# A change to a kernel

A Trainium2 kernel in Tile. Each change is traced through the code before it is run; then its result is given, and at the end why.

## The inputs

From the reference program:

~~~python
D_MODEL = 1024
BATCH = 1
SEQ = 256
DEPTH = 1
CONV_CH = D_MODEL // 2
CONV_K = 31
CONV_GROUPS = 8
POOL_CH = D_MODEL // 2
POOL_WINDOWS = (2, 4, 8, 16)
N_POOL_GROUPS = len(POOL_WINDOWS)
POOL_GROUP_CH = POOL_CH // N_POOL_GROUPS
POOL_GROUP_OUT = D_MODEL // N_POOL_GROUPS
N_BRANCH = 2
COL_A_VAL = CONV_CH
COL_A_GATE = 2 * CONV_CH
COL_POOL = 2 * CONV_CH + POOL_CH
COL_GATE_A = COL_POOL + D_MODEL
IN_COLS = COL_POOL + N_BRANCH * D_MODEL
D_FF = ((8 * D_MODEL // 3 + 127) // 128) * 128
FFN_K = 3
ALPHA = (2.0 * DEPTH) ** 0.25
BETA = (8.0 * DEPTH) ** -0.25
LN_EPS = 1e-5
N_MOD = 6
DEPTH_2 = 2
N_MIXERS = 3
GDN_DK = 128
GDN_DV = 128
GDN_HEADS = D_MODEL // GDN_DK
GDN_CONV = 4
GDN_CHUNK = 64
GDN_QK = GDN_HEADS * GDN_DK
GDN_V = GDN_HEADS * GDN_DV
GDN_IN = 2 * GDN_QK + 2 * GDN_V + 2 * GDN_HEADS
MOBA_DH = 128
MOBA_HEADS = D_MODEL // MOBA_DH
MOBA_BLOCK = 256
MOBA_TOPK = 3
MOBA_QBLOCK = 16
ROPE_THETA = 500000.0
ROPE_DIMS = MOBA_DH // 4
RET_DK = 256
def setup_inputs(seed=0):
    out = dict(first_inputs(seed))
    for name, value in second_inputs(seed + 1).items():
        if name != "x":
            out[name + "_2"] = value
    return out
def setup_inputs(seed=0):
    import zlib
    import numpy as np
    out = dict(_drawn_inputs(seed))
    spreads = {}
    factors = {'b_ada': 8.0,
     'b_dw_a': 8.0,
     'ln_a_g': 8.0,
     'ln_a_b': 49.013,
     'pool_scale': 8.0,
     'b_dw_f': 8.0,
     'a_norm_g_2': 22.712}
    for name, (base, spread) in spreads.items():
        noise = np.random.default_rng([zlib.crc32(name.encode()), seed]).standard_normal(out[name].shape)
        drawn = base * np.exp(spread * noise) if base else spread * noise
        out[name] = jnp.asarray(drawn.astype(out[name].dtype))
    for name, factor in factors.items():
        out[name] = (out[name] * factor).astype(out[name].dtype)
    return out
~~~

## The kernel

This version passes the check below. Parts that the changes do not touch are left out, as marked.

~~~python
from contextlib import ExitStack
import numpy as np
import concourse.bass as bass
import concourse.tile as tile
from concourse import mybir
from concourse._compat import with_exitstack
F32 = mybir.dt.float32
F32R = mybir.dt.float32r
AF = mybir.ActivationFunctionType
OP = mybir.AluOpType
PSUM = bass.MemoryType.PSUM
S = 256
D = 1024
KT = D // 128
CONV_K = 31
POOL_WINDOWS = (2, 4, 8, 16)
ALPHA = 2.0 ** 0.25
ALPHA2 = 4.0 ** 0.25
DFF = 2816
FT = DFF // 128
# ... lines 21 to 24 left out
C_ID, C_U, C_US, C_NM, C_CS = 0, 128, 256, 384, 512
C_PW = C_CS + 512
C_W = C_PW + 3
C_BAND = C_W
C_ALL = C_BAND + 4 * 384
def const_table():
    t = np.zeros((128, C_ALL), np.float32)
    i = np.arange(128)
    t[:, C_ID:C_ID + 128] = np.eye(128)
    t[:, C_U:C_U + 128] = i[:, None] <= i[None, :]
    t[:, C_US:C_US + 128] = i[:, None] > i[None, :]
    t[:, C_NM:C_NM + 128] = np.where(i[None, :] >= i[:, None], 0.0, -BIG)
    p = np.arange(S)
    for g, w in enumerate(POOL_WINDOWS):
        band = (p[:, None] <= p[None, :]) & (p[:, None] > p[None, :] - w)
        band = band / np.minimum(p + 1, w)[None, :] - np.eye(S)
# ... lines 41 to 43 left out
    inv = np.power(np.float32(500000.0), -np.arange(16, dtype=np.float32) / np.float32(16))
    ang = np.arange(S, dtype=np.float32)[None, :] * inv.astype(np.float32)[:, None]
    co, si = np.cos(ang).astype(np.float32), np.sin(ang).astype(np.float32)
    t[0:16, C_CS:C_CS + 256] = co
    t[16:32, C_CS:C_CS + 256] = co
    t[0:16, C_CS + 256:C_CS + 512] = -si
# ... lines 50 to 62 stand in the diff
        self.subs = [Sub(self, i, axis) for i in range(2 if axis else 1)]
        self.loaded = False
class Sub:
    def __init__(self, chunk, i, axis):
        self.chunk, self.i, self.axis = chunk, i, axis
        self.split = self.done = False
class Stream:
    def __init__(self, nc, ctx, tc, chunks, R, H, LA):
        self.nc, self.ch, self.R, self.H, self.LA = nc, chunks, R, H, LA
        self.raw_p = ctx.enter_context(tc.tile_pool(name="raw", bufs=R))
        self.hi_p = ctx.enter_context(tc.tile_pool(name="whi", bufs=H))
        self.lo_p = ctx.enter_context(tc.tile_pool(name="wlo", bufs=H))
        self.subs = [u for c in chunks for u in c.subs]
        self.ssub = [(i, u) for i, u in enumerate(self.subs) if u.chunk.kind == "s"]
        self.raws = [c for c in chunks if c.kind != "d"]
        self.pos = self.nl = self.nr = self.ns = 0
        self.held = [0, 0]
# ... lines 80 to 84 left out
    def _load(self, c):
        if c.kind == "d":
            if c.side is None:
                c.view = self.wd.tile([128, 1024], F32, tag="wd", name="wd", bufs=4)
            else:
                c.view = self.slot(c.side, [128, 1024], F32, "wd")
            self.nc.sync.dma_start(c.view, c.parts[0][1])
        else:
            c.raw = self.raw_p.tile([128, 2048], F32, tag="raw", name="raw")
            c.view = c.raw[:, 0:c.a * c.b].rearrange("p (a b) -> p a b", a=c.a)
            for sl, src in c.parts:
                self.nc.sync.dma_start(c.view if sl is None else c.view[:, :, sl], src)
        c.loaded = True
    def _split(self, u):
        c = u.chunk
        na, nb = c.a, c.b
        raw = c.view
# ... lines 102 to 104 left out
        elif u.axis == "k":
# ... lines 106 to 151 left out
class Side:
    def __init__(self):
        self.tasks = []
    def add(self, gen):
        self.tasks.append([gen, 1])
    def tick(self):
        for t in list(self.tasks):
            t[1] -= 1
            if t[1] <= 0:
                try:
                    t[1] = next(t[0]) or 1
                except StopIteration:
                    self.tasks.remove(t)
# ... lines 165 to 167 left out
class HL:
    def __init__(self, pairs, per):
        self.pairs, self.per = pairs, per
    def _at(self, w, kt, n):
        t = self.pairs[kt // self.per][w]
        i = kt % self.per
        return t[:, i, :] if n == 1 else t[:, i:i + n, :]
    def h(self, kt, n=1):
        return self._at(0, kt, n)
    def l(self, kt, n=1):
        return self._at(1, kt, n)
@with_exitstack
def model_kernel(ctx, tc, a, R=3, H=6, LA=4):
    nc = tc.nc
    v_, s_, g_, t_ = nc.vector, nc.scalar, nc.gpsimd, nc.tensor
# ... lines 183 to 186 left out
    def add(kind, w, r0, nk, c0, n, axis=None):
        chunks.append(Chunk([(None, wsrc(w, r0, nk, c0, n))], nk, n, kind, axis))
    def add_T(w, c0, kind="s"):
        add(kind, w, 0, KT, c0, 256, "n")
    def add_N(w, nchunk, kind="s"):
        for j in range(nchunk):
            add(kind, w, j * 256, 2, 0, D, "k")
    def add_N512(w, c0, c1, kind="f"):
        for kk in range(2):
            chunks.append(Chunk([(slice(0, 256), wsrc(w, kk * 512, 4, c0, 256)),
                                 (slice(256, 512), wsrc(w, kk * 512, 4, c1, 256))] if c1 != c0 + 256 else
                                [(None, wsrc(w, kk * 512, 4, c0, 512))], 4, 512, kind, "k"))
    w_ada, w_in = a["w_ada"][0], a["w_in"][0]
    def ffn_chunks(w13, w2):
        add_N512(w13, 0, DFF)
        for j in range(1, 11):
            add_T(w13, j * 256)
            add_T(w13, DFF + j * 256)
        add_N(w2, 11)
    for j in range(6, 14):
        add_T(w_in, j * 256, "f")
    chunks.append(Chunk([(None, a["w_pool"][0].rearrange("g p n -> p g n"))], 4, 256, "f", "k"))
    for j in range(2):
        add("f", a["w_pw_a"][0], 0, 4, j * 512, 512, "n")
    for j in range(8):
        add("d", a["w_out"][0], j * 128, 1, 0, D)
        chunks[-1].parts = [(None, a["w_out"][0][j * 128:(j + 1) * 128, :])]
        chunks[-1].side = None if j < 4 else j % 2
    ffn_chunks(a["w_up"][0], a["w_down"][0])
# ... lines 216 to 227 stand in the diff
    add_N512(bq, 2 * D, 2 * D + 256)
    for j in range(4):
        add_T(bq, j * 256)
        add_T(bq, D + j * 256)
    add_N512(bq, 2 * D + 512, 2 * D + 768, "s")
    add_N(a["b_w_out_2"][0], 4)
    ffn_chunks(a["f_w13_2"][1], a["f_w2_2"][1])
    const = ctx.enter_context(tc.tile_pool(name="const", bufs=1))
    xp = ctx.enter_context(tc.tile_pool(name="xp", bufs=1))
    gbp = ctx.enter_context(tc.tile_pool(name="gbp", bufs=1))
    hhp = ctx.enter_context(tc.tile_pool(name="hhp", bufs=1))
    sm = ctx.enter_context(tc.tile_pool(name="sm", bufs=4))
    psA = ctx.enter_context(tc.tile_pool(name="psA", bufs=4, space=PSUM))
    psB = ctx.enter_context(tc.tile_pool(name="psB", bufs=4, space=PSUM))
    def bank_a(name="acc"):
        return psA.tile([128, 512], F32, tag="acc", name=name)
    def bank_b(name="pb"):
        return psB.tile([128, 512], F32, tag="pb", name=name)
    ct = const.tile([128, C_W], F32, name="ct")
    cT = const.tile([128, 8], F32, name="cT")
    x = xp.tile([128, 2, D], F32, name="x")
    ident = ct[:, C_ID:C_ID + 128]
    U = ct[:, C_U:C_U + 128]
    US = ct[:, C_US:C_US + 128]
# ... lines 252 to 258 stand in the diff
    b_adaT = cols[:, 0:48]
    b_dwaT = cols[:, 48:52]
    lnagT = cols[:, 52:56]
    lnabT = cols[:, 56:60]
    pscT = cols[:, 60:68]
# ... lines 264 to 270 left out
    side = Side()
    tick = side.tick
    GB = {}
    def load_gb(key, gsrc, bsrc):
        gt = gbp.tile([128, D], F32, tag="g", name="gt")
        bt = gbp.tile([128, D], F32, tag="b", name="bt")
# ... lines 277 to 279 left out
    ROW = {}
    def fold(acc, w, k):
        if k == 0:
            v_.tensor_scalar(acc, w, cT[:, 0:1], None, op0=OP.mult)
        else:
            v_.scalar_tensor_tensor(acc, w, cT[:, k:k + 1], acc, OP.mult, OP.add)
    def ada_cols(acc, n, t, plus):
        pb = bank_b("mod")
# ... lines 288 to 293 left out
    def ada_row_start(m, pool):
        ROW[m] = pool.tile([128, D], F32, tag="row", name="row", bufs=1)
        nc.sync.dma_start(ROW[m], a["b_ada"][0][m * D:(m + 1) * D].partition_broadcast(128))
    def ada_row(acc, m, c0, n):
        pb = bank_b("row")
# ... lines 299 to 304 left out
    def ln_stats(y):
        st = sm.tile([128, 2, 6], F32, tag="st", name="st")
# ... lines 307 to 311 left out
    def h_tiles():
        X = HL([(hhp.tile([128, KT, 256], F32R, tag="hh", name="hh"),
                 hhp.tile([128, KT, 256], F32R, tag="hl", name="hl"))], KT)
        X.f = hhp.tile([128, KT, 256], F32, tag="hf", name="hf")
        return X
    def hl_write(dh, dl, src):
        s_.activation(dh, src, AF.Copy)
        v_.tensor_sub(dl, src, dh.bitcast(F32))
    def to_T(src, half, X, mod=None):
        ts = slice(half * 128, (half + 1) * 128)
        for b in range(2):
            pb = bank_b("tp")
            for i in range(4):
                kt = b * 4 + i
                t_.transpose(pb[:, i * 128:(i + 1) * 128], src[:, kt * 128:(kt + 1) * 128], ident)
            p3 = pb.rearrange("p (k t) -> p k t", k=4)
            if mod is None:
                s_.activation(X.f[:, b * 4:b * 4 + 4, ts], p3, AF.Copy)
                continue
            for i in range(4):
                kt = b * 4 + i
                sc, sh = (modT[:, m + kt:m + kt + 1] for m in mod)
                if b:
                    v_.tensor_scalar(X.f[:, kt, ts], p3[:, i, :], sc, sh, OP.mult, OP.add)
                else:
                    s_.activation(X.f[:, kt, ts], p3[:, i, :], AF.Identity, scale=sc, bias=sh)
    def split_X(X, half):
        ts = slice(half * 128, (half + 1) * 128)
# ... lines 340 to 353 left out
    def pair_T(X, f32=False):
        pb = bank_b()
# ... lines 356 to 365 left out
    def mm_N(out, wh, wl, X, kt, half, first, last):
        ts = slice(half * 128, (half + 1) * 128)
        lh, ll = X.h(kt)[:, ts], X.l(kt)[:, ts]
        t_.matmul(out, lh, wh, start=first, stop=False)
        t_.matmul(out, lh, wl, start=False, stop=False)
        t_.matmul(out, ll, wh, start=False, stop=last)
    def stage_N(X, nk, tail, part1, part2, f32=False, before=None, drain=True, early=None):
        acc = [[bank_a() for _ in range(2)] for _ in range(2)]
# ... lines 374 to 392 left out
        if drain:
            side.drain()
        held = [None] * tail
# ... lines 396 to 428 left out
    def group_N512(X, mid, evict):
        us = []
        accs = [bank_a("n0"), bank_a("n1")]
        for half in range(2):
            ts = slice(half * 128, (half + 1) * 128)
# ... lines 434 to 467 left out
    def res_part1(half, b, acc, gb, alpha, row=None, pool=None):
        xs = x[:, half, :]
        if b == 0:
            RS[half] = sm.tile([128, 2, 6], F32, tag="st", name="st")
        sl = slice(b * 512, (b + 1) * 512)
        src = acc
        if row is not None:
            src = pool.tile([128, 512], F32, tag="gm", name="gm", bufs=2)
            v_.tensor_mul(src, acc, row[:, sl])
        v_.scalar_tensor_tensor(xs[:, sl], xs[:, sl], alpha, src, OP.mult, OP.add)
        v_.bn_stats(RS[half][:, b, :], xs[:, sl])
        if b == 1:
            mv = sm.tile([128, 4], F32, tag="mv", name="mv")
            v_.bn_aggr(mv[:, 0:2], RS[half])
            mean, rstd = rstd_of(mv)
            ln_affine(half, gb, mean, rstd)
    with tc.tile_pool(name="blk1", bufs=1) as b1:
        with tc.tile_pool(name="pro", bufs=1) as pro:
# ... lines 486 to 508 left out
                t = W.raw_p.tile([128, 8, 256], F32, tag="raw", name="adak")
# ... lines 510 to 533 left out
            hF = hhp.tile([128, KT, 256], F32, tag="hf", name="hF")
# ... lines 535 to 546 left out
            st = {}
# ... lines 548 to 636 left out
            def p2(pb):
                return pb.rearrange("p (i t) -> p i t", i=2)
# ... lines 639 to 737 left out
            class MG:
                def __getitem__(self, i):
                    p, k, ts = i
                    return mg[k // 4][p, k % 4, ts]
            X = h_tiles()
# ... lines 743 to 751 left out
            def up2(half):
                side.drain()
                to_T(st[half], half, X, (32, 24))
            mid = stage_N(MG(), 8, 8, up1, up2, f32=True, drain=False, early=EARLY)
# ... lines 756 to 763 left out
        with tc.tile_pool(name="ff", bufs=2) as ff, tc.tile_pool(name="fh", bufs=1) as fp:
# ... lines 765 to 775 left out
            def up_first():
# ... lines 777 to 785 left out
                o0, o1 = otile(0), otile(1)
# ... lines 787 to 789 left out
            def row_gen():
# ... lines 791 to 799 left out
                for j in range(4):
                    ac = b1.tile([128, 512], F32, tag="ada", name="acc", bufs=4)
                    for i in range(2):
                        t = ld.pop(2 * j + i)
                        for k in range(4):
                            kk = i * 4 + k
# ... lines 806 to 833 left out
            X = h_tiles()
            side.add(row)
            mid = stage_N(f, FT, 4, lambda half, b, acc: res_part1(half, b, acc, "ln2", ALPHA, row=ROW[5], pool=b1),
                          lambda half: to_T(x[:, half, :], half, X))
    def ffn(X, mid, gb, last, gkey, gsrc):
        with tc.tile_pool(name="ff2", bufs=2) as ff, tc.tile_pool(name="fh2", bufs=1) as fp:
# ... lines 840 to 846 left out
            def first():
                bk = bank_a("ut")
                for half in range(2):
                    for i in range(2):
                        c0 = i * 256 + half * 128
                        t_.transpose(bk[:, c0:c0 + 128], nt[half][:, i * 128:(i + 1) * 128], ident)
                    if half == 0:
                        yield 2
                hl_write(f.h(0, 2), f.l(0, 2), bk.rearrange("p (i t) -> p i t", i=2))
            group_N512(X, mid, ev)
            load_gb(gb, *gsrc)
            side.add(first())
            for j in range(1, 11):
# ... lines 860 to 864 left out
                hl_write(f.h(2 * j, 2), f.l(2 * j, 2), sg.rearrange("p (i t) -> p i t", i=2))
            out = None if last else h_tiles()
            def p1(half, b, acc):
                res_part1(half, b, acc, gb, ALPHA2)
                if last and b == 1:
                    nc.sync.dma_start(a["out"][0, half * 128:(half + 1) * 128, :], x[:, half, :])
            mid = stage_N(f, FT, 4, p1, (lambda half: None) if last else (lambda half: to_T(x[:, half, :], half, out)))
        return out, mid
    def hv(pb):
        return pb.rearrange("p (h t) -> p h t", h=4)
    fine[0] = True
    with tc.tile_pool(name="gd", bufs=1) as gd:
        dtb = gd.tile([128, 8], F32, name="dtb")
        nc.sync.dma_start(dtb, a["a_dt_bias_2"][0].partition_broadcast(128))
        nal = gd.tile([128, 8], F32, name="nal")
        nc.sync.dma_start(nal, a["a_a_log_2"][0].partition_broadcast(128))
        ngb = gd.tile([128, 128], F32, name="ngb")
        nc.sync.dma_start(ngb, a["a_norm_g_2"][0].partition_broadcast(128))
        zg = gd.tile([128, 2, 8, 128], F32, name="zg")
        def z_group(j, mid):
            def evict(half, p):
                z4 = zg[:, half, j * 4:j * 4 + 4, :]
                s_.activation(z4, hv(p), AF.Silu)
                g_.tensor_tensor(z4, z4, ngb[:, None, :].to_broadcast([128, 4, 128]), OP.mult)
            group_N512(X, mid, evict)
        z_group(0, mid)
        load_gb("l1a", a["ln1_g_2"][0], a["ln1_b_2"][0])
        def small(name):
            return gd.tile([128, 2, 8], F32, name=name)
        beta, e1, xa, nx, e2, den, sv, s2, pl, gg = (small(n) for n in
                                                     ("beta", "e1", "xa", "nx", "e2", "den", "sv", "s2", "pl", "gg"))
# ... lines 896 to 903 stand in the diff
        for k in range(KT):
            o = pba[0:16, 0:256]
            t_.matmul(o, u.wh[:, k, :], X.h(k), start=(k == 0), stop=False)
            t_.matmul(o, u.wh[:, k, :], X.l(k), start=False, stop=False)
            t_.matmul(o, u.wl[:, k, :], X.h(k), start=False, stop=(k == KT - 1))
        W.done(u)
        baT = gd.tile([16, 256], F32, name="baT")
        s_.activation(baT, pba[0:16, 0:256], AF.Copy)
        s_.activation(nal, nal, AF.Exp)
        def gates_gen():
            yield YG1
            pb = bank_b("bat")
            for half in range(2):
                t_.transpose(pb[:, half * 16:half * 16 + 16], baT[:, half * 128:(half + 1) * 128], ident[0:16, 0:16])
            ba = gd.tile([128, 2, 16], F32, name="ba")
            v_.tensor_copy(ba, pb[:, 0:32].rearrange("p (h n) -> p h n", h=2))
            s_.activation(e1, ba[:, :, 0:8], AF.Exp, scale=-1.0)
            v_.tensor_tensor(xa, ba[:, :, 8:16], dtb[:, None, :].to_broadcast([128, 2, 8]), OP.add)
            v_.scalar_tensor_tensor(nx, xa, -1.0, xa, OP.mult, OP.min)
            s_.activation(e2, nx, AF.Exp)
            v_.tensor_scalar(e1, e1, 1.0, None, op0=OP.add)
            v_.reciprocal(beta, e1)
            yield 2
            v_.tensor_scalar(den, e2, 2.0, None, op0=OP.add)
# ... lines 928 to 938 stand in the diff
            pg = bank_b("pg")
            t_.matmul(pg[:, 0:16], U, gg.rearrange("p a b -> p (a b)"), start=True, stop=True)
            t_.matmul(pg[:, 16:24], US, gg[:, 0, :], start=True, stop=True)
            v_.tensor_copy(gc, pg[:, 0:24])
            for q in range(2):
                for half in range(2):
                    yield YG3
                    pb = bank_b("gr")
                    for i in range(4):
                        h = q * 4 + i
                        t_.matmul(pb[:, i * 128:(i + 1) * 128], gg[:, half, h:h + 1].to_broadcast([128, 128]), U,
                                  start=True, stop=True)
# ... lines 951 to 962 stand in the diff
        def conv4(tile0, out):
            pb = pair_T(X)
            ps = [pb[:, i * 256:(i + 1) * 256] for i in range(2)]
            for i in range(2):
                s_.activation(out[:, i, :], ps[i], AF.Copy, scale=aconvT[:, 3, tile0 + i:tile0 + i + 1])
            for sh in (1, 2, 3):
                for i in range(2):
                    t = tile0 + i
                    v_.scalar_tensor_tensor(out[:, i, sh:256], ps[i][:, 0:256 - sh], aconvT[:, 3 - sh, t:t + 1],
                                            out[:, i, sh:256], OP.mult, OP.add)
            s_.activation(out, out, AF.Silu)
        def pair_gen(j, qk):
            sqt = gd.tile([128, 2, 2, 256], F32, tag="sqt", name="sqt", bufs=1)
            for m in range(2):
                s_.activation(sqt[:, m], qk[:, m], AF.Square)
            while not st.get(("E", j // 2)):
                yield 1
            yield YP1
            pss = bank_a("pss")
            for m in range(2):
                for half in range(2):
                    for i in range(2):
                        cc = m * 4 + half * 2 + i
                        t_.matmul(pss[:, cc:cc + 1], sqt[:, m, i, half * 128:(half + 1) * 128], ones[:, 0:1],
                                  start=True, stop=True)
            hs = slice(2 * j, 2 * j + 2)
            v_.tensor_scalar(ssb[:, j, :], pss[:, 0:8], NORM_EPS, None, op0=OP.add)
            s4 = ssb[:, j, :].rearrange("p (a h i) -> p a h i", a=2, h=2)
            rc = sm.tile([128, 2, 2], F32, tag="rc", name="rc")
            v_.reciprocal(rc, s4[:, 1])
            g_.tensor_tensor(rk[:, :, hs], s4[:, 1], phalf[:, None, :].to_broadcast([128, 2, 2]), OP.pow)
            v_.tensor_scalar(rq[:, :, hs], s4[:, 0], 128.0 * NORM_EPS, None, op0=OP.mult)
            v_.tensor_mul(rho[:, :, hs], rc, beta[:, :, hs])
            qT, kT = qk[:, 0], qk[:, 1]
# ... lines 997 to 1060 stand in the diff
                tj = TL[:, :, j:j + 1, 0:w].to_broadcast([128, 2, n, w])
                tv = tmp[:, 0:2 * n * w].rearrange("p (s n w) -> p s n w", s=2, w=w)
# ... lines 1063 to 1079 stand in the diff
                t_.matmul(pb[:, cs[i]], lhs(i), rhs(i), start=True, stop=True)
            return pb
# ... lines 1082 to 1090 stand in the diff
                junk = gd.tile([128, 128], F32, tag="junk", name="junk", bufs=2)
                s_.activation(junk, p[:, cs[i]], AF.Square, accum_out=mss[:, half, q * 4 + i:q * 4 + i + 1])
            m = mss[:, half, q * 4:q * 4 + 4]
            v_.scalar_tensor_tensor(m, m, 1.0 / 128, rq[:, half, q * 4:q * 4 + 4], OP.mult, OP.add)
            g_.tensor_tensor(m, m, mhalf.to_broadcast([128, 4]), OP.pow)
        def scale_o(q, half):
            o = gd.tile([128, 4, 128], F32, tag="og", name="og", bufs=2)
            for i in H4:
                h = q * 4 + i
                v_.scalar_tensor_tensor(o[:, i, :], po[q, half][:, cs[i]], mss[:, half, h:h + 1], zg[:, half, h, :],
                                        OP.mult, OP.mult)
            og[q, half] = o
        def put_o(q, half):
            pb = bank_b("ot")
# ... lines 1105 to 1217 stand in the diff
            for i in range(2):
                for half in range(2):
                    cc = (i * 2 + half) * 128
                    t_.transpose(pb[:, cc:cc + 128], vT[:, i, half * 128:(half + 1) * 128], ident)
            for i in range(2):
                for half in range(2):
                    h = 2 * j + i
# ... lines 1225 to 1241 stand in the diff
        vN = mo.tile([128, 2, 8, 128], F32, name="vN")
        def v_group(j, mid):
            group_N512(X, mid, lambda half, p: s_.activation(vN[:, half, j * 4:j * 4 + 4, :], hv(p), AF.Copy))
        v_group(0, mid)
        load_gb("l1b", a["ln1_g_2"][1], a["ln1_b_2"][1])
        oT = HL([(mo.tile([128, KT, 256], F32R, name="oh"), mo.tile([128, KT, 256], F32R, name="ol"))], KT)
        msk = mo.tile([128, 3, 128], F32, name="msk")
        g_.memset(msk[:, 1, :], 0.0)
        pm = bank_b()
        t_.transpose(pm[:, 0:128], NM, ident)
# ... lines 1252 to 1254 left out
        scale = 128.0 ** -0.5
        cs_b = ct[0:32, None, C_CS:C_CS + 256].to_broadcast([32, 2, 256])
        sn_b = ct[0:32, None, C_CS + 256:C_CS + 512].to_broadcast([32, 2, 256])
        st = {"v": 1}
        def rope(out):
            pb = pair_T(X)
            p3 = pb.rearrange("p (i t) -> p i t", i=2)
            s_.activation(out, p3, AF.Copy)
            t1 = mo.tile([32, 2, 256], F32, tag="t1", name="t1", bufs=2)
# ... lines 1264 to 1267 left out
        def head_gen(h, qT, kT):
            yield 1
            pb = bank_b("sc")
            t_.matmul(pb[:, 0:128], qT[:, 0:128], kT[:, 0:128], start=True, stop=True)
            t_.matmul(pb[:, 128:384], qT[:, 128:256], kT, start=True, stop=True)
            p3 = pb[:, 0:384].rearrange("p (b t) -> p b t", b=3)
            sc = mo.tile([128, 3, 128], F32, tag="sc", name="sc", bufs=4)
# ... lines 1275 to 1278 left out
            v_.tensor_scalar(mx[:, 4:6], mx[:, 0:2], -scale, None, op0=OP.mult)
            s_.activation(sc[:, 0, :], sc[:, 0, :], AF.Exp, scale=scale, bias=mx[:, 4:5], accum_out=mx[:, 6:7])
            s_.activation(sc[:, 1:3, :], sc[:, 1:3, :], AF.Exp, scale=scale, bias=mx[:, 5:6], accum_out=mx[:, 7:8])
            rc = sm.tile([128, 2], F32, tag="rc2", name="rc2")
            v_.reciprocal(rc, mx[:, 6:8])
            v_.tensor_scalar(sc[:, 0, :], sc[:, 0, :], rc[:, 0:1], None, op0=OP.mult)
# ... lines 1285 to 1294 left out
            po = bank_b("po")
# ... lines 1296 to 1299 left out
        for j in range(4):
            qT = mo.tile([128, 2, 256], F32, tag="qT", name="qT", bufs=2)
            kT = mo.tile([128, 2, 256], F32, tag="kT", name="kT", bufs=2)
# ... lines 1303 to 1308 left out
        X = h_tiles()
# ... lines 1310 to 1312 left out
        mid = stage_N(oT, 8, 4, lambda half, b, acc: res_part1(half, b, acc, "l1b", ALPHA2),
# ... lines 1314 to 1337 left out
~~~

## The check

Each version is built for the chip and then run in the instruction-level simulator with its race detector on. The run must end, and the outputs must be finite and agree with the reference within bounds. A version can fail by a data race, a semaphore race, a deadlock, NaN or inf, wrong values, a read of memory that it has not written, or a refusal by the build. The simulator fills memory that was never written with NaN and refuses most reads of bytes that still belong to an earlier tile. Tile gives a tile its slot at its first write; tiles of one tag take their slots in the order in which the code first writes them, while other ready work may be reordered; a deadlock over slots is found when the kernel is built.

## Change 1, to the kernel above

~~~diff
--- before.py
+++ after.py
@@ -50,13 +50,15 @@
     t[16:32, C_CS + 256:C_CS + 512] = si
     t[:, C_PW] = -0.5
     t[:, C_PW + 1] = 0.5
-    t[:, C_PW + 2] = (i % 32) < 16
+    t[:, C_PW + 2] = np.where((i % 32) < 16, 0.0, -1.0)
     return t
 YA, YR, YR2 = 1, 2, 4
 KF, YA2, YC1, YC4, YC2, YC3 = 4, 3, 1, 3, 1, 1
 EARLY = 11
 VAR = 1
-YG1, YG2, YG3, YP1, YP2, YP3, YB, YT, YL, YV = 2, 3, 1, 5, 2, 1, 1, 8, 2, 6
+YG1, YG2, YG3, YP1, YP2, YP3, YV = 2, 3, 1, 5, 2, 1, 6
+YB, YT, YL, YW = (1, 1), (4, 4), (1, 1), (1, 1)
+ORDER = "qqzqqvvvv"
 class Chunk:
     def __init__(self, parts, a, b, kind, axis=None, rows=128):
         self.parts, self.a, self.b, self.kind, self.rows = parts, a, b, kind, rows
@@ -216,12 +218,15 @@
     aw = a["a_w_in_2"][0]
     add_N512(aw, 3 * D, 3 * D + 256)
     add("s", aw, 0, KT, 4096, 16)
-    for j in range(4):
-        add_T(aw, j * 256)
-        add_T(aw, D + j * 256)
-    add_N512(aw, 3 * D + 512, 3 * D + 768, "s")
-    for j in range(4):
-        add_T(aw, 2 * D + j * 256)
+    for n, kind in enumerate(ORDER):
+        j = ORDER[:n].count(kind)
+        if kind == "z":
+            add_N512(aw, 3 * D + 512, 3 * D + 768, "s")
+        elif kind == "v":
+            add_T(aw, 2 * D + j * 256)
+        else:
+            add_T(aw, j * 256)
+            add_T(aw, D + j * 256)
     add_N(a["a_w_out_2"][0], 4)
     ffn_chunks(a["f_w13_2"][0], a["f_w2_2"][0])
     bq = a["b_w_qkv_2"][0]
@@ -252,7 +257,7 @@
     NM = ct[:, C_NM:C_NM + 128]
     mhalf = ct[:, C_PW:C_PW + 1]
     phalf = ct[:, C_PW + 1:C_PW + 2]
-    pm16 = ct[:, C_PW + 2:C_PW + 3]
+    nm16 = ct[:, C_PW + 2:C_PW + 3]
     ones = const.tile([128, 128], F32, name="ones")
     cols = const.tile([128, 3 * 128 + 96], F32, name="cols")
     modT = const.tile([128, 48], F32, name="modT")
@@ -896,8 +901,7 @@
         rk, rq, rho, mss = small("rk"), small("rq"), small("rho"), small("mss")
         gc = gd.tile([128, 24], F32, name="gc")
         ssb = gd.tile([128, 4, 8], F32, name="ssb")
-        L0 = gd.tile([128, 8, 2, 256], F32, name="L0")
-        L1 = gd.tile([128, 8, 2, 128], F32, name="L1")
+        LL = gd.tile([128, 8, 2, 384], F32, name="LL")
         st = {}
         u = W.next()
         pba = bank_b("ba")
@@ -928,11 +932,10 @@
             v_.reciprocal(den, den)
             v_.tensor_mul(sv, e2, den)
             v_.tensor_mul(s2, sv, sv)
-            v_.tensor_scalar(pl, s2, 2.0 / 17, 2.0 / 15, OP.mult, OP.add)
-            for n in (13, 11, 9, 7, 5, 3, 1):
-                v_.tensor_mul(pl, pl, s2)
-                v_.tensor_scalar(pl, pl, 2.0 / n, None, op0=OP.add)
-            v_.tensor_mul(pl, pl, sv)
+            v_.tensor_scalar(pl, s2, 2.0 / 17, None, op0=OP.mult)
+            for n in (15, 13, 11, 9, 7, 5, 3):
+                v_.scalar_tensor_tensor(pl, pl, 2.0 / n, s2, OP.add, OP.mult)
+            v_.scalar_tensor_tensor(pl, pl, 2.0, sv, OP.add, OP.mult)
             v_.scalar_tensor_tensor(pl, xa, 0.0, pl, OP.max, OP.add)
             v_.scalar_tensor_tensor(gg, pl, -1.0, nal[:, None, :].to_broadcast([128, 2, 8]), OP.mult, OP.mult)
             yield YG2
@@ -951,12 +954,12 @@
                     for i in range(4):
                         h = q * 4 + i
                         p = pb[:, i * 128:(i + 1) * 128]
-                        d = L0[:, h, 1, 0:128] if half == 0 else L1[:, h, 1, :]
+                        d = LL[:, h, 1, half * 256:half * 256 + 128]
                         v_.scalar_tensor_tensor(d, p, gc[:, half * 8 + h:half * 8 + h + 1], NM, OP.subtract, OP.add)
                         if half == 1:
-                            s_.activation(L0[:, h, 1, 128:256], p, AF.Exp, bias=gc[:, 16 + h:17 + h])
+                            s_.activation(LL[:, h, 1, 128:256], p, AF.Exp, bias=gc[:, 16 + h:17 + h])
                     hs = slice(q * 4, q * 4 + 4)
-                    d = L0[:, hs, 1, 0:128] if half == 0 else L1[:, hs, 1, :]
+                    d = LL[:, hs, 1, half * 256:half * 256 + 128]
                     s_.activation(d, d, AF.Exp)
                 st["E", q] = True
         side.add(gates_gen())
@@ -997,64 +1000,49 @@
             for i in range(2):
                 yield YP3 if i else YP2
                 h = 2 * j + i
-                pb = bank_a("kk")
-                p0 = pb.rearrange("p (a t) -> p a t", a=2)
-                t_.matmul(p0[:, 0, :], kT[:, i, 0:128], kT[:, i, :], start=True, stop=True)
-                t_.matmul(p0[:, 1, :], kT[:, i, 0:128], qT[:, i, :], start=True, stop=True)
-                pb = bank_a("kk")
-                p1 = pb[:, 0:256].rearrange("p (a t) -> p a t", a=2)
-                t_.matmul(p1[:, 0, :], kT[:, i, 128:256], kT[:, i, 128:256], start=True, stop=True)
-                t_.matmul(p1[:, 1, :], kT[:, i, 128:256], qT[:, i, 128:256], start=True, stop=True)
-                for m in range(2):
-                    v_.scalar_tensor_tensor(L0[:, h, m, :], p0[:, m, :], rho[:, 0, h:h + 1], L0[:, h, 1, :],
-                                            OP.mult, OP.mult)
-                    v_.scalar_tensor_tensor(L1[:, h, m, :], p1[:, m, :], rho[:, 1, h:h + 1], L1[:, h, 1, :],
-                                            OP.mult, OP.mult)
+                for m, rhs in enumerate((kT, qT)):
+                    pb = bank_a("kk")
+                    t_.matmul(pb[:, 0:256], kT[:, i, 0:128], rhs[:, i, :], start=True, stop=True)
+                    t_.matmul(pb[:, 256:384], kT[:, i, 128:256], rhs[:, i, 128:256], start=True, stop=True)
+                    for half, c in enumerate((slice(0, 256), slice(256, 384))):
+                        v_.scalar_tensor_tensor(LL[:, h, m, c], pb[:, c], rho[:, half, h:h + 1], LL[:, h, 1, c],
+                                                OP.mult, OP.mult)
             st["L", j] = True
         RW = 1056
         rr = [gd.tile([128, RW], F32, tag=f"rr{i}", name="rr") for i in range(3)]
         tmp = gd.tile([128, 128], F32, tag="junk", name="tmp", bufs=2)
         wv = gd.tile([128, 2, 8, 128], F32, name="wv")
-        Tmb = gd.tile([128, 16, 128], F32, tag="tm", name="Tm")
-        Ttb = gd.tile([128, 16, 128], F32, tag="tt", name="Tt")
-        Tm = [Tmb[:, 0:8], Tmb[:, 8:16]]
-        Tt = [Ttb[:, 0:8], Ttb[:, 8:16]]
-        LM = [None] * 2
-        Xs = [None] * 2
-        for t in (Tmb, Ttb, *rr):
+        for t in rr:
             g_.memset(t, 0.0)
         g_.memset(rr[2][:, 0:1024:33], 1.0)
         GB4 = [slice(32 * b, 32 * b + 32) for b in range(4)]
+        Tm, Tt, F = {}, {}, []
         def LT(ck, h):
-            return L0[:, h, 0, 0:128] if ck == 0 else L1[:, h, 0, :]
-        def LTs(ck):
-            return L0[:, :, 0, 0:128] if ck == 0 else L1[:, :, 0, :]
-        def base_gen():
+            return LL[:, h, 0, ck * 256:ck * 256 + 128]
+        def base_gen(q):
             G, R, RT = rr
+            hs = slice(4 * q, 4 * q + 4)
             def blk(t):
                 return t[:, 0:1024].rearrange("p (i j) -> p i j", i=32)
             def sub(t):
                 return t.rearrange("p (s r) -> p s r", s=2)[:, :, 0:512].rearrange("p s (i j) -> p s i j", i=16)
             def combo(t, p):
-                return blk(t)[p].rearrange("p i c -> p c i")
-            while not all(st.get(("L", j)) for j in range(4)):
+                return blk(t)[p].rearrange("p i c -> p c i")[:, 0:8, :]
+            while not (st.get(("L", 2 * q)) and st.get(("L", 2 * q + 1)) and (q == 0 or st.get(("T", 0)))):
                 yield 1
+            if q:
+                g_.memset(RT, 0.0)
+                g_.memset(RT[:, 0:1024:33], 1.0)
             for p in GB4:
-                for ck in range(2):
-                    s_.activation(combo(G, p)[:, ck * 8:ck * 8 + 8, :], LTs(ck)[p, :, p], AF.Copy)
-            lm = gd.tile([128, 8, 128], F32, tag="sqt", name="lm0")
-            LM[0] = [lm[:, 0:4], lm[:, 4:8]]
-            LM[1] = [gd.tile([128, 4, 128], F32, tag="og", name="lm1", bufs=2) for _ in range(2)]
-            for t in (lm, *LM[1]):
+                src = LL[p, hs, 0, :].rearrange("p h (s t) -> p s h t", s=3)[:, 0:3:2, :, p]
+                s_.activation(combo(G, p).rearrange("p (c h) i -> p c h i", c=2), src, AF.Copy)
+            Tm[q] = gd.tile([128, 8, 128], F32, tag=f"tm{q}", name="Tm")
+            Tt[q] = gd.tile([128, 8, 128], F32, tag=f"tt{q}", name="Tt")
+            for t in (Tm[q], Tt[q]):
                 g_.memset(t, 0.0)
             v_.transpose(out=blk(R), in_=blk(G))
             RL, TL = sub(R), sub(RT)
             yield 1
-            for ck in range(2):
-                for p in GB4:
-                    for q in range(2):
-                        c1 = slice(p.start + 16, p.stop)
-                        s_.activation(LM[ck][q][p, :, c1], LTs(ck)[p, 4 * q:4 * q + 4, c1], AF.Copy, scale=pm16[p])
             for j in range(15):
                 n, w = 15 - j, j + 1
                 li = RL[:, :, j + 1:16, j:j + 1].to_broadcast([128, 2, n, w])
@@ -1063,17 +1051,22 @@
                 v_.tensor_mul(tv, li, tj)
                 v_.tensor_sub(TL[:, :, j + 1:16, 0:w], TL[:, :, j + 1:16, 0:w], tv)
                 if j % 3 == 2:
-                    yield YB
+                    yield YB[q]
             s_.activation(blk(R), blk(RT).rearrange("p i j -> p j i"), AF.Copy)
             v_.transpose(out=blk(G), in_=blk(RT))
             v_.transpose(out=blk(RT), in_=blk(R))
+            while q and not st.get(("lev", 0)):
+                yield 1
+            if not q:
+                F.append(hhp.tile([128, 2, 8, 128], F32, tag="hf", name="F"))
+                g_.memset(F[0][:, 1], 0.0)
+            s_.activation(F[0][:, 0], ident[:, None, :].to_broadcast([128, 8, 128]), AF.Copy)
             for p in GB4:
-                v_.tensor_copy(Ttb[p, :, p], combo(G, p)[:, 0:16, :])
-                s_.activation(Tmb[p, :, p], combo(RT, p)[:, 0:16, :], AF.Copy)
-            st["T"] = True
+                v_.tensor_copy(Tt[q][p, :, p], combo(G, p))
+                s_.activation(Tm[q][p, :, p], combo(RT, p), AF.Copy)
+            st["T", q] = True
         H4 = range(4)
         cs = [slice(i * 128, (i + 1) * 128) for i in H4]
-        GR = [(ck, q) for q in range(2) for ck in range(2)]
         def mm4(lhs, rhs, pb=None):
             pb = bank_b("m4") if pb is None else pb
             for i in H4:
@@ -1082,9 +1075,8 @@
         def neg(dst, src):
             v_.tensor_scalar(dst, src, -1.0, None, op0=OP.mult)
         po = {}
-        wt = {}
         og = {}
-        oT = []
+        oT = HL([None, None], 4)
         def rms(q, half):
             p = po[q, half]
             for i in H4:
@@ -1105,113 +1097,88 @@
             for i in H4:
                 t_.transpose(pb[:, cs[i]], og[q, half][:, i, :], ident)
             ts = slice(half * 128, (half + 1) * 128)
-            hl_write(oT[0].h(q * 4, 4)[:, :, ts], oT[0].l(q * 4, 4)[:, :, ts], hv(pb))
-        def tail_gen():
-            while not st.get("T"):
+            hl_write(oT.h(q * 4, 4)[:, :, ts], oT.l(q * 4, 4)[:, :, ts], hv(pb))
+        def tail_gen(q):
+            while not st.get(("T", q)):
                 yield 1
-            yield YT
-            X1 = [gd.tile([128, 8, 128], F32, tag=f"rr{ck}", name="X1") for ck in range(2)]
-            for ck, q in GR:
-                hs = slice(q * 4, q * 4 + 4)
-                pb = mm4(lambda i: LM[ck][q][:, i, :], lambda i: Tm[ck][:, q * 4 + i, :])
-                v_.scalar_tensor_tensor(X1[ck][:, hs, :], hv(pb), -1.0, ident[:, None, :].to_broadcast([128, 4, 128]),
-                                        OP.mult, OP.add)
-                if ck:
-                    yield YL
+            yield YT[q]
+            hs = slice(q * 4, q * 4 + 4)
+            X1 = [F[0][:, 0, 4 * ck:4 * ck + 4, :] for ck in range(2)]
+            Xs = [F[0][:, 1, 4 * ck:4 * ck + 4, :] for ck in range(2)]
+            tm = [Tm[q][:, 4 * ck:4 * ck + 4, :] for ck in range(2)]
+            tt = [Tt[q][:, 4 * ck:4 * ck + 4, :] for ck in range(2)]
             for ck in range(2):
-                Xs[ck] = gd.tile([128, 8, 128], F32, tag=("rr2", "sqt")[ck], name="Xs")
-                g_.memset(Xs[ck], 0.0)
-            for ck, q in GR:
-                hs = slice(q * 4, q * 4 + 4)
-                pb = mm4(lambda i: Tt[ck][:, q * 4 + i, :], lambda i: X1[ck][:, q * 4 + i, :])
-                s_.activation(Tm[ck][:, hs, :], hv(pb), AF.Copy)
-                pb = mm4(lambda i: X1[ck][:, q * 4 + i, :], lambda i: Tt[ck][:, q * 4 + i, :])
-                s_.activation(Tt[ck][:, hs, :], hv(pb), AF.Copy)
-                if ck:
-                    yield YL
-            for ck, q in GR:
-                hs = slice(q * 4, q * 4 + 4)
-                pb = mm4(lambda i: LT(ck, q * 4 + i), lambda i: Tm[ck][:, q * 4 + i, :])
+                pb = mm4(lambda i: LT(ck, q * 4 + i), lambda i: tm[ck][:, i, :])
+                for p in GB4:
+                    c = slice(p.start, p.start + 16)
+                    v_.scalar_tensor_tensor(X1[ck][p, :, c], hv(pb)[p, :, c], nm16[p], X1[ck][p, :, c], OP.mult, OP.add)
+            yield YL[q]
+            for ck in range(2):
+                pb = mm4(lambda i: tt[ck][:, i, :], lambda i: X1[ck][:, i, :])
+                pb2 = mm4(lambda i: X1[ck][:, i, :], lambda i: tt[ck][:, i, :])
+                s_.activation(tm[ck], hv(pb), AF.Copy)
+                s_.activation(tt[ck], hv(pb2), AF.Copy)
+            yield YL[q]
+            for ck in range(2):
+                pb = mm4(lambda i: LT(ck, q * 4 + i), lambda i: tm[ck][:, i, :])
                 for o in (0, 64):
-                    s_.activation(Xs[ck][o + 32:o + 64, hs, o:o + 32], hv(pb)[o + 32:o + 64, :, o:o + 32], AF.Copy)
-                if ck:
-                    yield YL
-            for ck, q in GR:
-                hs = slice(q * 4, q * 4 + 4)
-                pb = mm4(lambda i: Tt[ck][:, q * 4 + i, :], lambda i: Xs[ck][:, q * 4 + i, :])
+                    s_.activation(Xs[ck][o + 32:o + 64, :, o:o + 32], hv(pb)[o + 32:o + 64, :, o:o + 32], AF.Copy)
+            yield YL[q]
+            for ck in range(2):
+                pb = mm4(lambda i: tt[ck][:, i, :], lambda i: Xs[ck][:, i, :])
+                s_.activation(tm[ck][32:64, :, 0:32], hv(pb)[32:64, :, 0:32], AF.Copy, scale=-1.0)
+                pb = mm4(lambda i: Xs[ck][:, i, :], lambda i: tt[ck][:, i, :])
                 for o in (0, 64):
-                    neg(Tm[ck][o + 32:o + 64, hs, o:o + 32], hv(pb)[o + 32:o + 64, :, o:o + 32])
-                pb = mm4(lambda i: Xs[ck][:, q * 4 + i, :], lambda i: Tt[ck][:, q * 4 + i, :])
-                for o in (0, 64):
-                    neg(Tt[ck][o:o + 32, hs, o + 32:o + 64], hv(pb)[o:o + 32, :, o + 32:o + 64])
-                if ck:
-                    yield YL
-            for ck, q in GR:
-                hs = slice(q * 4, q * 4 + 4)
+                    neg(tt[ck][o:o + 32, :, o + 32:o + 64], hv(pb)[o:o + 32, :, o + 32:o + 64])
+            yield YL[q]
+            for ck in range(2):
                 pb = bank_b("m4")
                 for i in H4:
-                    t_.matmul(pb[:, i * 128:i * 128 + 64], LT(ck, q * 4 + i)[0:64, :], Tm[ck][0:64, q * 4 + i, 0:64],
+                    t_.matmul(pb[:, i * 128:i * 128 + 64], LT(ck, q * 4 + i)[0:64, :], tm[ck][0:64, i, 0:64],
                               start=True, stop=True)
-                s_.activation(Xs[ck][64:128, hs, 0:64], hv(pb)[64:128, :, 0:64], AF.Copy)
-                if ck:
-                    yield YL
-            for ck, q in GR:
-                hs = slice(q * 4, q * 4 + 4)
+                s_.activation(Xs[ck][64:128, :, 0:64], hv(pb)[64:128, :, 0:64], AF.Copy)
+            yield YL[q]
+            for ck in range(2):
                 pb = bank_b("m4")
                 for i in H4:
-                    t_.matmul(pb[0:64, i * 128:i * 128 + 64], Xs[ck][64:128, q * 4 + i, 0:64],
-                              Tt[ck][64:128, q * 4 + i, 64:128], start=True, stop=True)
-                neg(Tt[ck][0:64, hs, 64:128], hv(pb)[0:64, :, 0:64])
-                if ck:
-                    yield YL
-            while not all(st.get(("v", j)) for j in range(4)):
+                    t_.matmul(pb[0:64, i * 128:i * 128 + 64], Xs[ck][64:128, i, 0:64],
+                              tt[ck][64:128, i, 64:128], start=True, stop=True)
+                neg(tt[ck][0:64, :, 64:128], hv(pb)[0:64, :, 0:64])
+            if not q:
+                g_.memset(F[0][:, 1], 0.0)
+            st["lev", q] = True
+            yield YL[q]
+            while not (st.get(("v", 2 * q)) and st.get(("v", 2 * q + 1))):
                 yield 1
-            wtb = gd.tile([128, 16, 128], F32, tag="tm", name="wt")
-            wt[0], wt[1] = wtb[:, 0:8], wtb[:, 8:16]
-            for q in range(2):
-                hs = slice(q * 4, q * 4 + 4)
-                pb = mm4(lambda i: Tt[0][:, q * 4 + i, :], lambda i: wv[:, 0, q * 4 + i, :])
-                s_.activation(wt[0][:, hs, :], hv(pb), AF.Copy)
-            yield 1
-            for q in range(2):
-                hs = slice(q * 4, q * 4 + 4)
-                pb = mm4(lambda i: L0[:, q * 4 + i, 0, 128:256], lambda i: wt[0][:, q * 4 + i, :])
-                v_.tensor_sub(wv[:, 1, hs, :], wv[:, 1, hs, :], hv(pb))
-                po[q, 0] = mm4(lambda i: L0[:, q * 4 + i, 1, 0:128], lambda i: wt[0][:, q * 4 + i, :], bank_a("o0"))
-                rms(q, 0)
-            yield 1
-            for q in range(2):
-                hs = slice(q * 4, q * 4 + 4)
-                pb = mm4(lambda i: Tt[1][:, q * 4 + i, :], lambda i: wv[:, 1, q * 4 + i, :])
-                s_.activation(wt[1][:, hs, :], hv(pb), AF.Copy)
-                scale_o(q, 0)
-            yield 1
-            oh = gd.tile([128, KT, 256], F32R, tag="tt", name="oh")
-            oT.append(HL([(oh[:, 4 * i:4 * i + 4], gd.tile([128, 4, 256], F32R, tag=f"rr{i}", name="ol")) for i in range(2)], 4))
-            for q in range(2):
-                pb = bank_a("o1")
-                for i in H4:
-                    h = q * 4 + i
-                    t_.matmul(pb[:, cs[i]], L0[:, h, 1, 128:256], wt[0][:, h, :], start=True, stop=False)
-                    t_.matmul(pb[:, cs[i]], L1[:, h, 1, :], wt[1][:, h, :], start=False, stop=True)
-                po[q, 1] = pb
-                rms(q, 1)
-                put_o(q, 0)
-            yield 1
-            for q in range(2):
-                scale_o(q, 1)
-            yield 1
-            for q in range(2):
-                put_o(q, 1)
-                st["o", q] = True
-        for j in range(4):
-            qk = gd.tile([128, 2, 2, 256], F32, tag="qk", name="qk", bufs=2)
-            conv4(2 * j, qk[:, 0])
-            conv4(8 + 2 * j, qk[:, 1])
-            side.add(pair_gen(j, qk))
-        side.add(base_gen())
-        side.add(tail_gen())
-        z_group(1, None)
+            wt = gd.tile([128, 2, 4, 128], F32, tag=f"tm{q}", name="wt")
+            pb = mm4(lambda i: tt[0][:, i, :], lambda i: wv[:, 0, q * 4 + i, :])
+            s_.activation(wt[:, 0], hv(pb), AF.Copy)
+            yield YW[q]
+            pb = mm4(lambda i: LL[:, q * 4 + i, 0, 128:256], lambda i: wt[:, 0, i, :])
+            v_.tensor_sub(wv[:, 1, hs, :], wv[:, 1, hs, :], hv(pb))
+            po[q, 0] = mm4(lambda i: LL[:, q * 4 + i, 1, 0:128], lambda i: wt[:, 0, i, :], bank_b("o0"))
+            rms(q, 0)
+            yield YW[q]
+            pb = mm4(lambda i: tt[1][:, i, :], lambda i: wv[:, 1, q * 4 + i, :])
+            s_.activation(wt[:, 1], hv(pb), AF.Copy)
+            scale_o(q, 0)
+            yield YW[q]
+            pb = bank_b("o1")
+            for i in H4:
+                h = q * 4 + i
+                t_.matmul(pb[:, cs[i]], LL[:, h, 1, 128:256], wt[:, 0, i, :], start=True, stop=False)
+                t_.matmul(pb[:, cs[i]], LL[:, h, 1, 256:384], wt[:, 1, i, :], start=False, stop=True)
+            po[q, 1] = pb
+            rms(q, 1)
+            while not st.get(("T", 1)):
+                yield 1
+            oT.pairs[q] = (gd.tile([128, 4, 256], F32R, tag=f"tt{q}", name="oh"),
+                           gd.tile([128, 4, 256], F32R, tag=f"rr{q}", name="ol"))
+            put_o(q, 0)
+            scale_o(q, 1)
+            yield YW[q]
+            put_o(q, 1)
+            st["o", q] = True
         def v_gen(j, vT):
             yield YV
             pb = bank_a("vtp")
@@ -1225,17 +1192,36 @@
                     cc = (i * 2 + half) * 128
                     s_.activation(wv[:, half, h, :], pb[:, cc:cc + 128], AF.Copy, scale=rk[:, half, h:h + 1])
             st["v", j] = True
-        for j in range(4):
-            vT = gd.tile([128, 2, 256], F32, tag="qk", name="vT", bufs=2)
-            conv4(16 + 2 * j, vT)
-            side.add(v_gen(j, vT))
-        X = h_tiles()
+        for n, kind in enumerate(ORDER):
+            j = ORDER[:n].count(kind)
+            if kind == "z":
+                z_group(1, None)
+            elif kind == "v":
+                vT = gd.tile([128, 2, 256], F32, tag="vt", name="vT", bufs=3)
+                conv4(16 + 2 * j, vT)
+                side.add(v_gen(j, vT))
+            else:
+                qk = gd.tile([128, 2, 2, 256], F32, tag=("tm0", "tt0", "tm1", "tt1")[j], name="qk")
+                conv4(2 * j, qk[:, 0])
+                conv4(8 + 2 * j, qk[:, 1])
+                side.add(pair_gen(j, qk))
+                if j % 2:
+                    side.add(base_gen(j // 2))
+                    side.add(tail_gen(j // 2))
         def need(q):
             while not st.get(("o", q)):
                 tick()
+        nx = []
+        def p2(half):
+            if not nx:
+                nx.append(h_tiles())
+            to_T(x[:, half, :], half, nx[0])
+        while not st.get(("v", 3)):
+            tick()
         need(0)
-        mid = stage_N(oT[0], 8, 4, lambda half, b, acc: res_part1(half, b, acc, "l1a", ALPHA2),
-                      lambda half: to_T(x[:, half, :], half, X), before={4: lambda: need(1)})
+        mid = stage_N(oT, 8, 4, lambda half, b, acc: res_part1(half, b, acc, "l1a", ALPHA2),
+                      p2, before={4: lambda: need(1)})
+        X = nx[0]
     fine[0] = False
     X, mid = ffn(X, mid, "l2a", False, None, (a["ln2_g_2"][0], a["ln2_b_2"][0]))
     with tc.tile_pool(name="mo", bufs=1) as mo:
~~~

### Trace

Step 1, the hunks in order.
(a) Table column C_PW+2 goes from a 1/0 mask to 0/-1. The constants `YB`, `YT` and `YL` become pairs, and the pair `YW` and `ORDER` are new.
(b) Weight chunks are appended in `ORDER`.
(c) `pm16` becomes `nm16`.
(d) `L0` and `L1` merge into `LL` [128,8,2,384].
(e) The softplus polynomial is regrouped.
(f) The decay writes move to `LL`.
(g) `pair_gen` uses one `kk` bank per m. `base_gen(q)` and `tail_gen(q)` each run per four heads. `F` sits on hhp tag "hf"; `Tm`, `Tt`, `wt`, `oh` and `qk` share tags tm0, tt0, tm1, tt1.
(h) `po` moves from `bank_a` to `bank_b`.
(i) The main loop follows `ORDER`, `vT` has three buffers, and `h_tiles()` is called lazily in `p2`.

Step 2, chunk order. `ORDER` = q q z q q v v v v. The builder adds T(j) and T(D+j) for q, the z chunks at z, and T(2D+j) for v. The main loop consumes `conv4(2*j)`, `conv4(8+2*j)`, `z_group(1, None)` and `conv4(16+2*j)` with the same `ORDER[:n].count(kind)`. The sequences agree item by item.

Step 3, polynomial. Old: ((s2·2/17+2/15)·s2+2/13)…+2, times sv. New: 2/17·s2, then (pl+2/n)·s2 for n = 15 down to 3, then (pl+2)·sv. Expanding both gives the same series.

Step 4, `LL` columns. Half 0 writes 0:128, half 1 writes 256:384, and the cross decay takes 128:256. In `pair_gen`, m=0 writes plane 0 from plane 1, then m=1 overwrites plane 1 in place, so E is read before it is destroyed. The second matmul's `start=True` clears bits in the bank, but the group at 0:256 is already complete; by the Trainium skill's PSUM page only bits are cleared, not data. `LT(1,h)` = 256:384 matches.

Step 5, gather into G. `LL[p, hs, 0, :]` is [32,4,384]; split s=3 and step `0:3:2` keeps thirds 0 and 2, then `p` picks 32 columns: [32,2,4,32]. The destination `combo(G,p)` is [32,8,32] split to [32,2,4,32]. Both have three free dims and combo index ck·4+h. The write-back into `Tt[q][p, :, p]` ([32,8,32]) uses that index, as does `tm[ck] = Tm[q][:, 4*ck:4*ck+4]`.

Step 6, is G stale for q=1? After pass 0, G holds transposed results in all combos. Combos 0:8 are rewritten; 8:32 hold finite near-identity data, which lands in rows of R with c≥8, never read back through `[:, 0:8, :]`. RT is cleared and its diagonal (`0:1024:33`) set again. Views reach column 528+511=1039 of 1056, all cleared at the start.

Step 7, does dropping `LM` stay right? `pb` = L·T with L unmasked and T block-diagonal by 16. For rows 16..31 and columns 0..15 of a 32-block, only the 16 columns of L under T11 contribute, giving L21·T11. The update touches `X1[ck][p, :, c]`, c the first 16 columns, with scalar `nm16[p]`: 0 for the upper 16 rows, -1 for the lower. So X1 = I − L21·T11 as formerly. Rows scaled by 0 hold finite products, since the masked exponent gives 0. One PSUM input and two SBUF operands in one quadrant are legal.

Step 8, levels. `tt`ᵀ·X1 = T·X1 goes to `tm`; X1ᵀ·`tt` is its transpose, to `tt`; both products are issued before either write. At 32, `tm` is negated only at [32:64, 0:32]. Is the lower-right block needed? The next and last read is `tm[ck][0:64, i, 0:64]`, so no. `Xs` starts at zero: memset in `base_gen(0)`, and again before `st["lev", 0]` for q=1. X1 is refilled with identity after q=1 waits on `("lev", 0)`.

Step 9, tags with one buffer. tm0: qk0, Tm0, wt0. Tm0 is first written after `("L",0)` and `("L",1)`, so qk0 and qk1 reads are traced. wt0 comes after the last `tm` read. tt0: qk1, Tt0, oh0; oh0 follows the `tt[1]` product. tm1 and tt1 go likewise after `("L",2)`, `("L",3)`. ol0 and ol1 take rr0 and rr1, G and R, used by `base_gen(1)`; the loop `while not st.get(("T", 1))` stands before them. Every tile holds 1024 words. `rr` is somewhat larger.

Step 10, "hf". F is [128,2,8,128] = 8 KiB, the size of X.f. Would any later read of X.f follow F's first write? Visible users in this block are `X.h` and `X.l`, and `pair_T(X)` defaults to `f32=False`; its body is left out. The next tile's X.f write is in `p2`, after `side.drain()` in `stage_N` has ended every read of F.

Step 11, is there a hold on "junk"? `tmp` now lives until `base_gen(1)` ends, and tail 0's `rms` may draw four `junk` tiles meanwhile from two slots. Tile allocates from a free pool, so they cycle through the other slot, each released by its own Square.

Step 12, PSUM. Could `bank_b` run out at 4? `pair_T` in the main code may hold one across ticks; tail 0 holds `po` (one) across the T1 wait; tail 1 holds `pb` and `pb2`, released within the same stretch: four at most. When tail 0 takes a second bank in `put_o`, tail 1 has at most its own `po`: again four. `stage_N` takes four `bank_a`; the only remaining `bank_a` user, `v_gen`, is finished by `while not st.get(("v", 3))`. og has two slots; each tail holds at most one.

Step 13, circular waits between generators. lev0 needs T0 only; T1 needs lev0; o0 needs v0, v1 and T1; o1 needs T1 and v2, v3. No cycle. `vT` with three buffers is looser than two.

Step 14, rebound names. `nx = []` replaces a tile that `gates_gen` uses early, and `p2` is redefined. `gates_gen` reaches its `nx` line after `YG1` = 2 ticks, long before the loop ends: `("v",…)` aside, pair generators wait on E, after it. The old `p2` belongs to the finished first block. `X = nx[0]` needs `p2(0)` inside `stage_N`; those lines are left out.

Step 15, space. tm+tt+qk were 8+8+8 KiB; now 16 plus 6 for vt. The total shrinks.

Step 16, weighing. No fault was followed to its end. The riskiest new access is F in the slot of "hf" while X is still in use, closed by `conv4` calling `pair_T(X)` without `f32`; next is the reuse of rr0 and rr1, closed by the wait on `("T", 1)`. What is left is a possible slot deadlock or an unseen line of `stage_N`. The forecast is a pass.

Verdict before the run: it passes the check (chance of passing: 82 in 100).

### Result

The version passed the check.

## Why change 1 passed

A near version deadlocked:

~~~text
DeadlockException: Deadlock detected!
Tile raw_4872 (needed by I-4873, InstDMACopy from kernel.py::98) is waiting for a slot of tag 'raw' (without tag= or offset=, a tile's tag is its name) of pool 'raw' (bufs=3); all of that tag's slots are held by raw_4438, raw_4540, raw_4771.
Tile vtp_4818 (needed by I-4819, InstMatmult from kernel.py::1188) is waiting for a slot of tag 'acc' of pool 'psA' (bufs=4); all of that tag's slots are held by acc_4737, acc_4738, acc_4739, acc_4740.
If the tiles on a line above must be live at the same time, raise bufs= for their tag or give some of them another tag.
  line 1318, in kernel: with _tile.TileContext(nc) as tc:
~~~

From that version to this one:

~~~diff
--- before.py
+++ after.py
@@ -1217,4 +1217,6 @@
                 nx.append(h_tiles())
             to_T(x[:, half, :], half, nx[0])
+        while not st.get(("v", 3)):
+            tick()
         need(0)
         mid = stage_N(oT, 8, 4, lambda half, b, acc: res_part1(half, b, acc, "l1a", ALPHA2),
~~~

The place closest to breaking is the four-buffer PSUM pool `psA`. `stage_N` fills it with `acc = [[bank_a() for _ in range(2)] for _ in range(2)]`, and those accumulators stay open until the last contraction tile. The fifth tile onward needs the output of `tail_gen(1)`, and `tail_gen(1)` cannot set `("o", 1)` before `("v", 3)`. That flag is set at the end of `v_gen(3, ...)`, which first sleeps through `yield YV` and then takes `pb = bank_a("vtp")`.

The near version lacked the loop `while not st.get(("v", 3))` before `need(0)`. `need(0)` waits only for the first four heads, so `v_gen(3)` could still be asleep when the accumulators took their slots. Its message shows this: `vtp_4818` waits for tag `acc`, held by `acc_4737` to `acc_4740`. The wait on `raw_4872` is likely a consequence of the same stall. The added loop ticks until `v_gen(3)` has issued its transposes and copies, so its bank is written before any accumulator.

The rule, from the code and the message: a generator needed to finish the accumulators must not draw from their full pool after they have. The other `bank_a` users, `pss` and `kk`, end earlier, since `("o", 0)` waits on `("T", 1)`, and that on `("L", 2)` and `("L", 3)`.

On a chip. No chip run of this version is shown, and a pass in the simulator leaves that open.

The trace in hindsight. The forecast was right. Step 12 decided it: `stage_N` takes four `bank_a`, and `v_gen` is finished by the added loop, which is exactly what the near version lacked. Step 11 is false at "may draw four `junk` tiles": before the `("T", 1)` wait `tail_gen(0)` calls `rms` for both halves, four each, so eight. The cycling through the other slot still holds. Step 13's chain omits the banks, which step 12 supplies. Steps 10, 12 and 14 lean on left-out bodies of `pair_T` and `stage_N`. The pass settles the doubt over a slot deadlock in step 16, and that over `F` on tag "hf" for the simulator.

To carry over. When background generators are made to run on into a stage that holds every buffer of a PSUM pool, check that each generator the stage depends on has already taken its last tile from that pool.
